# A change to a kernel

A Trainium2 kernel in raw Bass. Each change is traced through the code before it is run; then its result is given, and at the end why.

## The inputs

From the reference program:

~~~python
D_MODEL = 1024
BATCH = 1
SEQ = 256
DEPTH = 1
EPS = 1e-6
CONV_WIDTH = 4
MIX_WIDTH = 2 * D_MODEL
ATT_HEAD_DIM = 64
ATT_WIDTH = MIX_WIDTH // 4
ATT_HEADS = ATT_WIDTH // ATT_HEAD_DIM
Q_BLOCK = 128
SSD_HEAD_DIM = 64
SSD_WIDTH = MIX_WIDTH // 2
SSD_HEADS = SSD_WIDTH // SSD_HEAD_DIM
SSD_GROUPS = 2
SSD_STATE = 128
SSD_CHUNK = 128
SSD_CONV_DIM = SSD_WIDTH + 2 * SSD_GROUPS * SSD_STATE
DT_MIN = 0.001
DT_MAX = 0.1
LRU_WIDTH = MIX_WIDTH // 4
LRU_BLOCKS = 8
LRU_BLOCK_DIM = LRU_WIDTH // LRU_BLOCKS
LRU_C = 8.0
IN_SIZES = (ATT_WIDTH, ATT_WIDTH, ATT_WIDTH, ATT_WIDTH, ATT_HEADS,
            SSD_WIDTH, SSD_CONV_DIM, SSD_HEADS,
            LRU_WIDTH, LRU_WIDTH)
D_IN = sum(IN_SIZES)
DEPTH_2 = 2
MIX_WIDTH_2 = D_MODEL // 2
RET_HEAD_DIM = 128
RET_HEADS = MIX_WIDTH_2 // RET_HEAD_DIM
RET_CHUNK = 128
ROPE_BASE = 10000.0
RWKV_HEAD_DIM = 64
RWKV_HEADS = MIX_WIDTH_2 // RWKV_HEAD_DIM
DECAY_LORA = 64
AAA_LORA = 64
GATE_LORA = 128
CONV_WIDTH_2 = 3
N_GROUPS = 4
def setup_inputs(seed=0):
    out = dict(first_inputs(seed))
    for name, value in second_inputs(seed + 1).items():
        if name != "x":
            out[name + "_2"] = value
    return out
def setup_inputs(seed=0):
    import zlib
    import numpy as np
    out = dict(_drawn_inputs(seed))
    spreads = {}
    factors = {'q_norm_g': 7.177,
     'k_norm_g': 8.0,
     'ssd_conv_b': 2.712,
     'lru_b_a': 8.0,
     'lru_b_x': 8.0,
     'norm1_g_2': 4.027,
     'norm2_g_2': 4.43,
     'final_norm_g_2': 25.321,
     'b_ada_2': 3.425,
     'b_gate_2': 8.0,
     'ret_gn_g_2': 31.384,
     'rwkv_w_lora_2': 2.986,
     'rwkv_k_k_2': 200.0,
     'rwkv_k_a_2': 5.444,
     'rwkv_gn_g_2': 200.0,
     'b_router_group_2': 31.305,
     'b_router_expert_2': 21.041,
     'rwkv_w0_2': 3.062}
    for name, (base, spread) in spreads.items():
        noise = np.random.default_rng([zlib.crc32(name.encode()), seed]).standard_normal(out[name].shape)
        drawn = base * np.exp(spread * noise) if base else spread * noise
        out[name] = jnp.asarray(drawn.astype(out[name].dtype))
    for name, factor in factors.items():
        out[name] = (out[name] * factor).astype(out[name].dtype)
    return out
~~~

## The kernel

This version passes the check below. Parts that the changes do not touch are left out, as marked.

~~~python
import math
from collections import namedtuple
from contextlib import ExitStack
import numpy as np
import concourse.bass as bass
from concourse import mybir
F32 = mybir.dt.float32
I32 = mybir.dt.int32
ALU = mybir.AluOpType
ACT = mybir.ActivationFunctionType
AX = mybir.AxisListType
P = 128
S = 256
NT = S // P
D = 1024
ND = D // P
EPS = 1e-6
LAYERS = 2
A_H, A_D = 8, 64
A_W = A_H * A_D
N_A = A_W // P
# ... lines 22 to 38 left out
N_M = MW // P
# ... lines 40 to 49 left out
CHUNK = 64
# ... lines 51 to 53 left out
SLAB = 4096
CAP = 32
QUAD = P // CAP
# ... lines 57 to 60 left out
def constants():
# ... lines 62 to 64 left out
    out["ident"] = (r == c)
# ... lines 66 to 103 left out
def chain(eng, sem, past=0):
# ... lines 105 to 110 left out
class Core:
# ... lines 112 to 117 left out
    def const(self, name):
        at, n = self.columns[name]
        return self.consts[:, at:at + n]
# ... lines 121 to 126 left out
        for sem in reversed(sems):
# ... lines 128 to 140 left out
ROW_F, ROWS = 32, P
# ... lines 142 to 148 left out
FIRST_TILES = [(-1, 0, ROW_F + A_H, None)]
# ... lines 150 to 155 left out
ADA_AT = (19, 21, 23, 26, 30, 33, 36, 39, 41)
ADA_STEPS = {t: [("sum", g)] for g, t in enumerate(ADA_AT)}
ADA_STEPS |= {t + 1: [("turn", g)] for g, t in enumerate(ADA_AT)}
LATE_STEPS = [[], [], [("sum", 9)], [("turn", 9)]] + 8 * [[]] + [[("sum", 10)], [("turn", 10)]] + 4 * [[]] + [[("sum", 11)], [("turn", 11)]] + 4 * [[]]
# ... lines 160 to 166 stand in the diff
    "state_done state_copied off_done off_added spread floored exps_done masked y_done y_stored "
    "z_silu gated squared summed ssd_ln ssd_rstd ssd_ready "
    "qk_squared qk_summed qk_ln qk_rstd qk_ready logits_done peak_done probs_done peak_chain scaled turned "
    "copied_left copied_right out_done out_copied z_att_silu att_ready "
    "lru_conv lru_exp lru_gates sigmoids rate_done tanh_done a_done square_done root_done lru_chain z_lru_silu lru_ready lru_pads "
    "out_used x_summed pos_chain reduced sines layer_rows_turned mod_chain"
).split()
FirstSignals = namedtuple("FirstSignals", FIRST_SIGNALS + ["ring_loaded", "ada_loaded"])
class First:
    def __init__(self, k, sem):
        self.k, self.nc, self.sem = k, k.nc, sem
        self.made = self.taken = self.rows = 0
# ... lines 179 to 183 left out
    def fill(self, pe, tiles):
        k, nc, sem = self.k, self.nc, self.sem
        while self.made < tiles * ND:
            t, j = self.made // ND, self.made % ND
            s, c, w, half = FIRST_TILES[t]
            if j == 0:
                if s < 0:
                    pe.wait_ge(sem.dtf_loaded, 32)
                elif FIRST_TILES[t - 1][0] != s:
                    self.wait_slab(pe, s)
# ... lines 194 to 200 stand in the diff
            else:
                ins = nc.tensor.matmul(k.ps[:, t % 2, 0:w], k.u_in[:, j, half * P:(half + 1) * P], slab[:, j, c:c + w],
                                       start=j == 0, stop=j == ND - 1)
# ... lines 204 to 207 left out
    def modulate(self, pe, steps):
        k, nc, sem = self.k, self.nc, self.sem
        for kind, g in steps:
            if kind == "turn":
                pe.wait_ge(sem.ada_stored, g + 1)
                rows = k.const("ident").rearrange("p (i c) -> p i c", c=32)[:, :, 0]
                for c in range(2):
                    ins = nc.tensor.matmul(k.ps[:, 7, 4 * c:4 * c + 4], k.ada_rows[:, c * P:(c + 1) * P], rows, start=True, stop=True)
# ... lines 216 to 220 left out
            for i in range(4):
                r = slice(32 * i, 32 * i + 32)
                ins = nc.tensor.matmul(k.ps[r, 7, 0:256], k.ones[:, 0:32], k.ada_sum[:, g % 2, i * 256:(i + 1) * 256], start=True, stop=True)
            ins.then_inc(sem.ada_summed, 1)
    def take_sums(self, act, steps):
        k, nc, sem = self.k, self.nc, self.sem
        for kind, g in steps:
            if kind == "turn":
                act.wait_ge(sem.mods_turned, g + 1)
                nc.scalar.activation(k.mods[:, 8 * g:8 * g + 8].rearrange("p (i c) -> p c i", c=2),
                                     k.ps[:, 7, 0:8].rearrange("p (c i) -> p c i", i=4), ACT.Copy).then_inc(sem.mods_copied, 1)
            else:
                act.wait_ge(sem.ada_summed, g + 1)
                nc.scalar.activation(k.ada_rows[:, :], k.ps[:, 7, 0:256], ACT.Copy).then_inc(sem.ada_stored, 1)
    def scale(self, dve, rows):
        k, nc, sem = self.k, self.nc, self.sem
        while self.rows < rows:
            n = self.rows
# ... lines 239 to 252 left out
            self.rows += 1
    def store(self, act, tiles):
        k, nc, sem = self.k, self.nc, self.sem
        while self.taken < tiles:
# ... lines 257 to 266 left out
            elif t < T_Q:
                out = k.mix[:, N_A + t - T_Z, :]
# ... lines 269 to 280 left out
            nc.scalar.activation(out, src, ACT.Copy).then_inc(sem.stored, 1)
            self.taken += 1
def first_loads(k, f, block):
    nc, io, sem = k.nc, k.io, f.sem
    slabs = first_slabs(k)
    @block.sync
    def _(sp):
# ... lines 288 to 294 left out
        x_tok = io["x"][0].rearrange("(t p) d -> p t d", p=P)
        for t in range(NT):
            sp.dma_start(k.x_tok[:, t, :], x_tok[:, t, :]).then_inc(sem.x_loaded, 16)
# ... lines 298 to 302 left out
        sp.wait_ge(sem.rows_cleared, 1)
# ... lines 304 to 318 left out
def first_params(k, f, block):
    nc, io, sem = k.nc, k.io, f.sem
    tile_rows = lambda ap: ap.rearrange("(r c) -> r c", c=P)
    row = lambda name: tile_rows(io[name][0])
    taps = lambda name: io[name][0].rearrange("i (r c) -> (i r) c", c=P)
    parts = [("ssd_w", TAPS * N_C, taps("ssd_conv_w")), ("ssd_b", N_C, row("ssd_conv_b")), ("ssd_g", N_X, row("ssd_norm_g")),
             ("lru_w", TAPS * N_L, taps("lru_conv_w")), ("lru_b", N_L, row("lru_conv_b")), ("lru_b_a", N_L, row("lru_b_a")),
             ("lru_b_x", N_L, row("lru_b_x")), ("lru_lambda", N_L, row("lru_lambda")),
             ("q_norm", 1, io["q_norm_g"]), ("k_norm", 1, io["k_norm_g"])]
    at, cols, loads = ND, {"norm": k.cols[:, 0:ND]}, []
    for name, r, src in parts:
        cols[name] = k.cols[:, at:at + r]
        for c in range(0, P, src.shape[1]):
            loads.append((k.rows[at:at + r, c:c + src.shape[1]], src))
# ... lines 333 to 336 left out
    def _(dve):
# ... lines 338 to 343 left out
        nc.vector.memset(k.dec_rows[0:32, :], 0.0).then_inc(sem.rows_cleared, 1)
    @block.gpsimd
    def _(pool):
        nc.gpsimd.memset(k.w_dtf[:, :, :], 0.0).then_inc(sem.dtf_cleared, 1)
# ... lines 348 to 350 left out
        nc.gpsimd.memset(k.ones[:, :], 1.0)
        nc.gpsimd.memset(k.lru_w[:, :, :, :], 0.0).then_inc(sem.cleared, 1)
        nc.gpsimd.memset(k.xbc_raw[:, :, 0:TAPS - 1], 0.0).then_inc(sem.pads_cleared, 1)
# ... lines 354 to 367 left out
            later.append((k.w_router[:, l, :, a:a + n], io[f"w_router_{name}_2"].rearrange("l (k p) c -> l p k c", p=P)[l]))
            later.append((k.b_router[:, l, a:a + n], io[f"b_router_{name}_2"][l].rearrange("(o c) -> o c", o=1).broadcast_to([P, n])))
    f.later_loads = later
    f.n_row_loads, f.n_later_loads = len(loads) + 1, len(later)
# ... lines 372 to 377 stand in the diff
        act.dma_start(k.rows[0:ND, :], io["norm_g"][0].rearrange("(r c) -> r c", c=P)).then_inc(sem.norm_loaded, 16)
        act.wait_ge(sem.dtf_cleared, 1)
        w_in = io["w_in"][0].rearrange("(k p) c -> p k c", p=P)
        act.dma_start(k.w_dtf[:, :, 0:X_H], w_in[:, :, COL_DT:COL_DT + X_H]).then_inc(sem.dtf_loaded, 16)
        act.dma_start(k.w_dtf[:, :, ROW_F:ROW_F + A_H], w_in[:, :, COL_F:COL_F + A_H]).then_inc(sem.dtf_loaded, 16)
        act.wait_ge(sem.c_loaded, 16)
# ... lines 384 to 425 stand in the diff
    parts.append(float(np.float32(round((2 * math.pi - parts[0]) * 2 ** 21) / 2 ** 21)))
    parts.append(2 * math.pi - parts[0] - parts[1])
    magic = 1.5 * 2 ** 23
    angle, turns = k.angle, k.turns
# ... lines 430 to 433 left out
    step(nc.vector.tensor_scalar(angle[:, :], angle[:, :], k.const("inv_freq"), None, ALU.mult))
# ... lines 435 to 444 left out
def row_of(k, h, n=P):
    return k.const("ident")[0:ROWS, h:h + 1].broadcast_to([ROWS, n])
def ssd_inputs(k, f, block):
    nc, sem, cols = k.nc, f.sem, f.cols
    raw, xc, tok = k.xbc_raw, k.xc, k.tok
    head_bank = lambda b, t: 2 + 2 * b + t
    @block.tensor
    def _(pe):
        f.fill(pe, 3)
# ... lines 454 to 459 stand in the diff
        pe.wait_ge(sem.dec_done, 1)
        pe.wait_ge(sem.rows_copied, 1)
        for i, src in enumerate((k.sp_rows[0:32, 0:P], k.sp_rows[0:32, P:S], k.dec_rows[0:32, :], k.cs_rows[0:32, 0:P],
                                 k.cs_rows[0:32, P:S])):
            nc.tensor.transpose(k.ps[:, 2, i * 32:(i + 1) * 32], src, k.const("ident")[0:32, 0:32])
# ... lines 465 to 479 left out
        for g in range(X_G):
            ins = nc.tensor.transpose(k.ps[:, 5, g * P:(g + 1) * P], xc[:, N_X + g, 0:P], k.const("ident"))
        ins.then_inc(sem.b_turned, 1)
        for b in range(2):
# ... lines 484 to 490 left out
            for t in range(NT):
                for i in range(4):
                    ins = nc.tensor.transpose(k.ps[:, head_bank(b, t), i * P:(i + 1) * P], xc[:, 4 * b + i, t * P:(t + 1) * P],
                                              k.const("ident"))
            ins.then_inc(sem.x_turned, 1)
    @block.scalar
    def _(act):
# ... lines 498 to 504 left out
        nc.scalar.activation(k.dec_rows[0:X_H, :], k.cs_rows[0:X_H, 0:P], ACT.Exp, bias=k.cs_rows[0:X_H, P - 1:P], scale=-1.0
# ... lines 506 to 524 left out
    def _(dve):
        step = chain(dve, sem.sp_chain)
        n = f.n_rows
        rows = slice(0, ROW_F + A_H)
        y, e, w, w2 = (k.soft[rows, i, :] for i in range(4))
        sp = k.sp_rows[rows, :]
        dve.wait_ge(sem.small_loaded, 64)
        dve.wait_ge(sem.stored, 1)
        step(nc.vector.tensor_scalar(y, k.dtf[rows, :], k.row_p[rows, 0:1], k.row_p[rows, 1:2], ALU.add, ALU.mult))
# ... lines 534 to 541 left out
        step(nc.vector.tensor_scalar(e, sp, k.row_p[rows, 2:3], None, ALU.mult))
        for c in range(NT):
            r = slice(c * P, (c + 1) * P)
            nc.vector.tensor_tensor_scan(k.cs_rows[0:X_H, r], k.ones[0:X_H, 0:P], k.soft[0:X_H, 1, r], 0.0, ALU.mult, ALU.add)
        fr = slice(ROW_F, ROW_F + A_H)
        nc.vector.tensor_tensor_scan(k.cs_rows[fr, :], k.ones[fr, :], k.soft[fr, 1, :], 0.0, ALU.mult, ALU.add
# ... lines 548 to 565 left out
        dve.wait_ge(sem.pads_cleared, 1)
# ... lines 567 to 590 left out
def ssd_scan(k, f, block):
    nc, sem, cols = k.nc, f.sem, f.cols
    xc, tok, lm = k.xc, k.tok, k.lmat
    z = k.mix[:, N_A:N_A + N_X, :]
    spread_bank, y_bank = (6, 2), (3, 5)
    square, rstd = k.ssd_square, k.ssd_rstd
    @block.tensor
    def _(pe):
        def spread(r):
# ... lines 600 to 604 left out
            ins.then_inc(sem.spread, 1)
        pe.wait_ge(sem.cb_copied, 1)
        spread(0)
# ... lines 608 to 619 left out
        for r in range(N_X):
            if r + 1 < N_X:
                spread(r + 1)
# ... lines 623 to 640 left out
    def _(act):
# ... lines 642 to 644 left out
        for j in range(N_X):
            ins = nc.scalar.activation(xc[:, j, :], xc[:, j, :], ACT.Copy, scale=k.d_pairs[:, j:j + 1])
        ins.then_inc(sem.scaled_x, 1)
        act.wait_ge(sem.state_done, 1)
        nc.scalar.activation(k.state[:, :, :], k.ps[:, 2:4, :], ACT.Copy).then_inc(sem.state_copied, 1)
# ... lines 650 to 663 left out
        for g in range(X_G):
            act.wait_ge(sem.gated, g + 1)
            nc.scalar.activation(square[:, g, :, :], z[:, 4 * g:4 * g + 4, :], ACT.Square).then_inc(sem.squared, 1)
            f.store(act, (24, 26)[g])
        nc.scalar.preload_act_table_set("natural_log_exp_and_others")
        for g in range(X_G):
            act.wait_ge(sem.summed, g + 1)
            nc.scalar.activation(rstd[:, g, :], k.ps[:, (4, 6)[g], 0:S], ACT.Ln, bias=k.eps[:, 0:1]).then_inc(sem.ssd_ln, 1)
            act.wait_ge(sem.ssd_ln, g + 1)
            nc.scalar.activation(rstd[:, g, :], rstd[:, g, :], ACT.Exp, scale=-0.5).then_inc(sem.ssd_rstd, 1)
    @block.vector
    def _(dve):
        def floor(r):
            dve.wait_ge(sem.spread, r + 1)
# ... lines 678 to 683 left out
        f.scale(dve, 4)
# ... lines 685 to 691 left out
        for r in range(N_X):
# ... lines 693 to 697 left out
            f.scale(dve, 4 + 2 * (r + 1))
# ... lines 699 to 706 left out
        f.scale(dve, 34)
        for g in range(X_G):
            dve.wait_ge(sem.ssd_rstd, g + 1)
            for j in range(4 * g, 4 * g + 4):
                ins = nc.vector.scalar_tensor_tensor(z[:, j, :], z[:, j, :], cols["ssd_g"][:, j:j + 1], rstd[:, g, :],
                                                     ALU.mult, ALU.mult)
        ins.then_inc(sem.ssd_ready, 1)
        f.scale(dve, 48)
SPANS = ((0, 0, P), (1, P, 3 * P))
def attention(k, f, block):
    nc, sem, cols = k.nc, f.sem, f.cols
    q, kk, v, z, probs, probs_t = k.q, k.k_att, k.v, k.z_att, k.probs, k.probs_t
    flat = lambda t: t[:, :, :].rearrange("p j s -> p (j s)")
    mix = k.mix[:, 0:N_A, :]
    done = lambda j: T_V + -(-10 * (j + 1) // 6)
    @block.tensor
    def _(pe):
        for n in range(2):
# ... lines 725 to 730 left out
            for b in range(2):
                ins = nc.tensor.matmul(k.ps[:, 2 + 2 * n + b, :], k.const("mean_64"), k.qk_square[:, n, b * 512:(b + 1) * 512],
# ... lines 733 to 735 left out
        def logits(j):
# ... lines 737 to 740 left out
            for t, a, b in SPANS:
# ... lines 742 to 747 left out
                for i in range(2):
                    ins = nc.tensor.matmul(k.ps[:, 2 + i, b - P:b], k.const("ident"), k.first_const("neg_upper"),
                                           start=False, stop=True)
            ins.then_inc(sem.logits_done, 1)
        def turn_probs(j):
# ... lines 753 to 756 left out
            for i in range(2):
                for b in range(3):
                    ins = nc.tensor.transpose(k.ps[:, 4 + i, b * P:(b + 1) * P], probs[:, j % 2, i, b * P:(b + 1) * P], k.const("ident"))
            ins.then_inc(sem.turned, 1)
# ... lines 761 to 782 left out
    def _(act):
        f.store(act, T_XL)
        act.wait_ge(sem.stored, T_XL)
        for n, src in enumerate((kk, q)):
            nc.scalar.activation(k.qk_square[:, n, :], flat(src), ACT.Square).then_inc(sem.qk_squared, 1)
            f.store(act, (30, 32)[n])
        for n in range(2):
# ... lines 790 to 794 left out
            nc.scalar.activation(sq, sq, ACT.Exp, scale=-0.5).then_inc(sem.qk_rstd, 1)
        f.store(act, T_V)
        for j in range(N_A + 2):
            if j < N_A:
                for i in range(2):
                    act.wait_ge(sem.peak_done, 2 * j + i + 1)
                    for t, a, b in SPANS:
                        nc.scalar.activation(probs[:, j % 2, i, a:b], k.ps[:, 2 + i, a:b], ACT.Exp, bias=k.peak[:, j, i, t:t + 1],
                                             accum_out=k.total[:, j, i, t:t + 1]).then_inc(sem.probs_done, 1)
            if 1 <= j <= N_A:
                act.wait_ge(sem.turned, j)
                if j >= 3:
                    act.wait_ge(sem.out_done, j - 2)
                nc.scalar.activation(probs_t[:, (j - 1) % 2, 1, :], k.ps[:, 5, 0:3 * P], ACT.Copy).then_inc(sem.copied_right, 1)
            f.store(act, done(j))
    @block.vector
    def _(dve):
        step = chain(dve, sem.peak_chain)
        step(nc.vector.tensor_scalar(cols["q_norm"], cols["q_norm"], A_D ** -0.5, None, ALU.mult))
        for n, (t, gain) in enumerate(((kk, "k_norm"), (q, "q_norm"))):
            dve.wait_ge(sem.qk_rstd, n + 1)
            nc.vector.scalar_tensor_tensor(flat(t), flat(t), cols[gain], k.qk_square[:, n, :], ALU.mult, ALU.mult).then_inc(sem.qk_ready, 1)
            f.scale(dve, 48 + 2 * (n + 1))
        for j in range(N_A + 2):
# ... lines 819 to 825 left out
            if 1 <= j <= N_A:
                dve.wait_ge(sem.turned, j)
# ... lines 828 to 830 left out
            if j >= 2:
                dve.wait_ge(sem.out_done, j - 1)
                nc.vector.tensor_copy(mix[:, j - 2, :], k.ps[:, 6, 0:S]).then_inc(sem.out_copied, 1)
# ... lines 834 to 841 left out
            f.scale(dve, 52 + (j + 1) * 5)
def lru_taps(k, f, dve, i):
    nc, sem, cols = k.nc, f.sem, f.cols
# ... lines 845 to 857 left out
def modulation_turned(k, f, pe):
    nc, sem = k.nc, f.sem
    pe.wait_ge(sem.later_loaded, 16 * f.n_later_loads)
    pe.wait_ge(sem.sigmoids, 4)
    for g, n in enumerate(f.layer_rows):
        ins = nc.tensor.transpose(k.ps[:, 1, g * P:g * P + n], k.layer_rows[0:n, g, :], k.const("ident")[0:n, 0:n])
    ins.then_inc(sem.layer_rows_turned, 1)
def modulation(k, f, dve):
    nc, sem = k.nc, f.sem
# ... lines 867 to 869 left out
        ins = nc.vector.tensor_copy(k.layer_cols[:, g * P:g * P + n], k.ps[:, 1, g * P:g * P + n])
    step(ins)
    dve.wait_ge(sem.mods_copied, N_ADA)
    for l, cols in enumerate(k.cols_2):
# ... lines 874 to 876 left out
        for n, name in enumerate(("norm1", "norm2")):
            scale = mod[:, (3 * n + 1) * ND:(3 * n + 2) * ND]
            ins = nc.vector.scalar_tensor_tensor(scale, scale, 1.0, cols[name], ALU.add, ALU.mult)
    step(ins)
def lru_and_out(k, f, block):
    nc, io, sem, cols = k.nc, k.io, f.sem, f.cols
    r, gate, a, t, xc, z = k.lru_r, k.lru_gate, k.lru_a, k.lru_t, k.lru_xc, k.z_lru
    mix = k.mix
# ... lines 885 to 887 left out
    def _(pe):
# ... lines 889 to 891 left out
        for n in range(2 * N_L):
            if n == 6:
                pe.wait_ge(sem.sigmoids, 2)
            ins = nc.tensor.matmul(gate_ps(n), k.lru_w[:, n // N_L, n % N_L, :], xc[:, n % N_L, :], start=True, stop=True)
            if n % 2:
# ... lines 897 to 907 stand in the diff
            if n in ready:
                pe.wait_ge(*ready[n])
            slab = f.slab(RING_SLABS + n, D)
# ... lines 911 to 917 stand in the diff
                    ins.then_inc(sem.x_summed, 1)
            if n < 3:
                ins.then_inc(sem.out_used, 1)
            if n == 2:
                modulation_turned(k, f, pe)
    @block.scalar
    def _(act):
# ... lines 925 to 936 left out
        act.wait_ge(sem.rate_done, 1)
        nc.scalar.activation(t[:, :, :], r[:, :, :], ACT.Tanh).then_inc(sem.tanh_done, 1)
        nc.scalar.activation(a[:, :, :], r[:, :, :], ACT.Exp, scale=-1.0).then_inc(sem.a_done, 1)
        act.wait_ge(sem.square_done, 1)
# ... lines 941 to 949 stand in the diff
        sp, e, w1, w2, rate = (k.lru_small[:, i, :] for i in range(5))
        dve.wait_ge(sem.lru_exp, 2)
        log1p_steps(nc, step, sp, e, w1, w2)
        step(nc.vector.scalar_tensor_tensor(rate, rate, 0.0, sp, ALU.max, ALU.add))
        step(nc.vector.tensor_scalar(rate, rate, 8.0, None, ALU.mult))
        f.scale(dve, 86)
        dve.wait_ge(sem.z_att_silu, 1)
        dve.wait_ge(sem.out_copied, N_A)
        nc.vector.tensor_tensor(mix[:, 0:N_A, :], mix[:, 0:N_A, :], k.z_att[:, :, :], ALU.mult).then_inc(sem.att_ready, 1)
# ... lines 959 to 964 left out
        f.scale(dve, 91)
# ... lines 966 to 969 left out
        f.scale(dve, 96)
        dve.wait_ge(sem.root_done, 1)
        step(nc.vector.memset(t[:, :, 0:1], 1.0))
        step(nc.vector.tensor_tensor(gate[:, :, :], gate[:, :, :], t[:, :, :], ALU.mult))
        for j in range(N_L):
            ins = nc.vector.tensor_tensor_scan(r[:, j, :], a[:, j, :], gate[:, j, :], 0.0, ALU.mult, ALU.add)
# ... lines 976 to 984 stand in the diff
    def at(name, kb, shape, dt=F32):
        end[0] = max(end[0], kb + math.prod(shape) / 256)
        return k.nc.alloc_sbuf_tensor_at(name, [P, *shape], dt, offset=base + int(kb * 1024))
    k.u_in, k.mix = at("u", 0, [ND, S]), at("mix", 8, [MIX // P, S])
    k.ada_ring, k.ada_sum = at("ada_ring", 24, [ADA_SLOTS, ADA_ROWS, ADA_COLS]), at("ada_sum", 48, [2, ADA_COLS])
    k.x_junk = at("x_squares", 8, [NT, D])
# ... lines 991 to 993 left out
    k.ada_rows, k.rows, k.cols = at("ada_rows", 57.5, [256]), at("rows", 58.5, [P]), at("cols", 59, [P])
# ... lines 995 to 998 left out
    k.x_rstd, k.lru_small = at("x_rstd", 65.3125, [NT]), at("lru_small", 65.375, [5, N_L])
    k.peak, k.total = at("peak", 65.5, [N_A, 2, 2]), at("total", 65.5625, [N_A, 2, 2])
    k.c_silu, k.diag = at("c_silu", 65.75, [ND]), at("rstd_diagonal", 66.75, [NT, P])
# ... lines 1002 to 1020 left out
    k.x_tok = k.x[:, :, :].rearrange("p j s -> p (j s)").rearrange("p (t d) -> p t d", t=NT)
def first_block(k):
# ... lines 1023 to 1025 left out
    ring = [nc.alloc_semaphore(name=f"ring{i}_loaded") for i in range(SLOTS)]
# ... lines 1027 to 1038 left out
STEPS = QUAD * SLAB // 8
def expert_rows(io, l, g, part, first=0, count=4):
    rows = io[("w_exp_gate_2", "w_exp_up_2", "w_exp_down_2")[g % 3]][l, part, g // 3, :, first:first + count, :, :]
    return rows.rearrange("p j e c -> p (j e c)")
# ... lines 1043 to 1062 left out
IN_TILES = [(0, 0, P, None), (0, P, P, None)]
# ... lines 1064 to 1083 left out
def turn(nc, k, out, src, half, by="ident_64"):
    return nc.tensor.matmul(out, src, k.const(by)[half, :], start=True, stop=True)
class Layer:
    def __init__(self, k, l, sems):
        self.k, self.l, self.nc = k, l, k.nc
        self.sem = sems
# ... lines 1090 to 1102 left out
    def products(self, pe, upto):
        k, nc = self.k, self.nc
        while self.made < upto:
            t, j = self.made // ND, self.made % ND
            s, c, w, half = IN_TILES[t]
# ... lines 1108 to 1116 left out
            if half is None:
                ins = nc.tensor.matmul(k.ps[:, IN_BANK[t], 0:S], slab[:, j, c:c + w], k.h[:, j, :],
                                       start=j == 0, stop=j == ND - 1)
            else:
                ins = nc.tensor.matmul(k.ps[:, IN_BANK[t], 0:w], k.h[:, j, half * P:(half + 1) * P], slab[:, j, c:c + w],
# ... lines 1122 to 1127 left out
    def store(self, act, place):
        k, nc = self.k, self.nc
        for t in range(N_RW + self.taken, FILLS[place] // ND):
# ... lines 1131 to 1133 left out
            if i < 8:
                ins = nc.scalar.activation(k.p_ret[:, i, :], src, ACT.Copy)
            elif i < 10:
                ins = nc.scalar.activation(k.v_ret[:, i - 8, :], k.ps[:, IN_BANK[t], :], ACT.Copy)
            elif i < 14:
                ins = nc.scalar.activation(k.p_ret[:, 12 + i - 10, :], src, ACT.Silu)
            else:
                ins = nc.scalar.activation(k.p_conv[:, i - 14, :], src, ACT.Copy)
            ins.then_inc(self.sem.stored, 1)
            self.taken += 1
def layer_params(k):
# ... lines 1145 to 1147 left out
    for l in range(LAYERS):
        row = lambda name: tile_rows(io[name][l])
        parts = [("b_ada", 6 * ND, row("b_ada_2")), ("b_gate", 3 * ND, row("b_gate_2")),
                 ("norm1", ND, row("norm1_g_2")), ("norm2", ND, row("norm2_g_2")), ("mu", N_K, row("rwkv_mu_2")),
                 ("ret_g", N_M, row("ret_gn_g_2")), ("w0", N_M, row("rwkv_w0_2")), ("a0", N_M, row("rwkv_a0_2")),
                 ("k_k", N_M, row("rwkv_k_k_2")), ("k_a", N_M, row("rwkv_k_a_2")),
                 ("r_k", N_M, io["rwkv_r_k_2"][l].rearrange("(j h) c -> j (h c)", h=2)),
                 ("rwkv_g", N_M, row("rwkv_gn_g_2")),
# ... lines 1156 to 1169 left out
    l, sem, past, io = y.l, y.sem, y.past, k.io
# ... lines 1171 to 1238 left out
def norm_in(k, y, block):
    nc, sem, past = k.nc, y.sem, y.past
    mod = k.mod[:, y.l, :]
    @block.scalar
    def _(act):
# ... lines 1244 to 1247 left out
        nc.scalar.activation(k.rstd[:, :], k.ps[:, 2, 0:S], ACT.Ln, bias=k.eps[:, 0:1]).then_inc(sem.ln_done, 1)
        act.wait_ge(sem.ln_done, past.ln_done + 1)
        nc.scalar.activation(k.rstd[:, :], k.rstd[:, :], ACT.Exp, scale=-0.5).then_inc(sem.rstd_done, 1)
# ... lines 1251 to 1261 left out
    def _(dve):
        if y.l == 0:
            router_weights(k, y, dve)
        dve.wait_ge(sem.rstd_done, past.rstd_done + 1)
        for j in range(ND):
            nc.vector.scalar_tensor_tensor(k.h[:, j, :], k.x[:, j, :], mod[:, ND + j:ND + j + 1], k.rstd[:, :],
# ... lines 1268 to 1270 left out
def router_weights(k, y, dve):
    sem = y.sem
    by_row = lambda a, n: a.rearrange("p (j o) -> p j o", o=1).broadcast_to([P, a.shape[1], n])
    mod_8 = k.const("mod_8").rearrange("p (o c) -> p o c", o=1).broadcast_to([P, 2 * ND, ND])
# ... lines 1275 to 1277 left out
        ins = dve.tensor_tensor(k.w_shift[:, l, :, :], k.w_router[:, l, :, :], by_row(mod[:, 0:ND], N_G + N_E), ALU.mult)
    ins.then_inc(sem.shift_ready, 1)
    dve.wait_ge(sem.shift_ready, 1)
    for l in range(LAYERS):
        gain = k.mod[:, l, 4 * ND:5 * ND]
        dve.tensor_tensor(k.w_router[:, l, :, :], k.w_router[:, l, :, :], by_row(gain, N_G + N_E), ALU.mult)
def router_products(k, y, pe):
    sem = y.sem
    pe.wait_ge(sem.shift_ready, 1)
    sums = k.ps[:, 7, 0:LAYERS * (N_G + N_E)]
    rows = k.ps[:, 7, 128:128 + LAYERS * 2 * ND]
    spread = k.spread_mod[:, :, :, :].rearrange("p l (n j) c -> p (l n) j c", n=2)
    for j in range(ND):
        pe.matmul(sums, k.ones[:, 0:P], k.w_shift[:, :, j, :], start=j == 0, stop=j == ND - 1, skip_group_check=True)
    at = k.columns["by_8"][0] + P - P // ND
    for j in range(ND):
        ins = pe.matmul(rows, k.consts[:, at - P // ND * j:at - P // ND * j + P], spread[:, :, j, :], start=False,
                        stop=j == ND - 1, skip_group_check=True)
    ins.then_inc(sem.shift_done, 1)
def router_constants(k, y, dve):
    sem = y.sem
# ... lines 1299 to 1303 left out
def keep_busy(k, pe, bank, n):
    for _ in range(n):
        pe.matmul(k.ps[:, bank, 0:S], k.const("mean_d"), k.consts[:, 0:S], start=True, stop=True)
def squares(k, y, act):
    sem, past = y.sem, y.past
    for i in range(ND // 2):
# ... lines 1310 to 1312 left out
        act.activation(k.h[:, js, :], k.x[:, js, :], ACT.Square).then_inc(sem.squared, 1)
def mean_of_squares(k, y, pe):
    sem, past = y.sem, y.past
    for j in range(ND):
        if j % 2 == 0:
            pe.wait_ge(sem.squared, past.squared + j // 2 + 1)
        ins = pe.matmul(k.ps[:, 2, 0:S], k.const("mean_d"), k.h[:, j, :], start=j == 0, stop=j == ND - 1)
    ins.then_inc(sem.mean_done, 1)
def rwkv_inputs(k, y, block):
    nc, sem, past, cols = k.nc, y.sem, y.past, k.cols_2[y.l]
# ... lines 1323 to 1329 left out
    def _(pe):
# ... lines 1331 to 1346 left out
        for b in range(2):
            ins = nc.tensor.matmul(k.ps[:, 6 + b, :], k.const("sum_64"), flat(e[:, :, :])[:, b * 512:(b + 1) * 512],
# ... lines 1349 to 1353 left out
        for b in range(2):
            ins = nc.tensor.matmul(k.ps[:, 4 + b, :], k.const("sum_64"), flat(k.bonus[:, :, :])[:, b * 512:(b + 1) * 512],
# ... lines 1356 to 1369 left out
    def _(act):
        def keep(t):
            i = RW_ORDER[t]
            act.wait_ge(sem.tile_done, past.tile_done + t + 1)
            nc.scalar.activation(pf[:, i, :], k.ps[:, IN_BANK[t], 0:S], ACT.Copy, scale=k.keep[:, y.l, i:i + 1]
# ... lines 1375 to 1391 left out
        nc.scalar.activation(e[:, :, :], kh[:, :, :], ACT.Square).then_inc(sem.kk_sq, 1)
        keep(6)
        act.wait_ge(sem.g_done, past.g_done + 1)
        nc.scalar.activation(k.rwkv_gate[:, :, :], two(4), ACT.Copy).then_inc(sem.g_stored, 1)
# ... lines 1396 to 1399 left out
        nc.scalar.activation(e[:, :, :], e[:, :, :], ACT.Exp, scale=-0.5).then_inc(sem.kk_rstd, 1)
# ... lines 1401 to 1403 left out
        nc.scalar.activation(e[:, :, :], dm[:, :, :], ACT.Exp, scale=-LW_SCALE).then_inc(sem.exps, 1)
        keep(10)
        act.wait_ge(sem.used, past.used + 2)
        nc.scalar.activation(e[:, :, :], dm[:, :, :], ACT.Exp, scale=LW_SCALE).then_inc(sem.exps, 1)
# ... lines 1408 to 1410 left out
        nc.scalar.activation(e[:, :, :], dm[:, :, :], ACT.Exp, scale=LW_SCALE).then_inc(sem.exps, 1)
        nc.scalar.activation(k.chunk_ends[:, :, :], k.chunk_ends[:, :, :], ACT.Exp, scale=LW_SCALE).then_inc(sem.ends_ready, 1)
        keep(13)
    @block.vector
    def _(dve):
# ... lines 1416 to 1428 left out
        for j in range(N_M):
            ins = nc.vector.tensor_tensor_scan(cs[:, j, :], k.const("resets"), sw[:, j, :], 0.0, ALU.mult, ALU.add)
# ... lines 1431 to 1477 left out
def rwkv_chunks(k, y, block):
    nc, sem, past = k.nc, y.sem, y.past
# ... lines 1480 to 1482 left out
    every = lambda name: k.const(name).rearrange("p (o c) -> p o c", o=1).broadcast_to([P, NC * N_M, CHUNK])
# ... lines 1484 to 1605 left out
    def _(act):
# ... lines 1607 to 1611 left out
        nc.scalar.activation(kb_tok[:, :, 2, :, :].rearrange("p n j d -> p n (j d)"), k.ps[:, 6:8, 0:N_M * CHUNK],
                             ACT.Copy).then_inc(sem.kb_stored, 1)
        for n in range(len(LEVELS)):
            for g in range(2):
                act.wait_ge(sem.z_done, past.z_done + 2 * n + g + 1)
                nc.scalar.activation(z[:, 2 * g:2 * g + 2, :, :].rearrange("p c j s -> p c (j s)"),
                                     k.ps[:, 2:4, 0:N_M * CHUNK], ACT.Copy).then_inc(sem.z_stored, 1)
# ... lines 1619 to 1635 left out
    def _(pool):
        ident = k.const("ident_64").rearrange("p (o c) -> p o c", o=1).broadcast_to([P, N_M, CHUNK])
        pool.wait_ge(sem.inv_in, past.inv_in + 1)
        for c in range(NC):
            nc.gpsimd.tensor_tensor(inv[:, c, 0, :, :], inv[:, c, 0, :, :], ident, ALU.add).then_inc(sem.inv_ready, 1)
        for c in range(NC):
            pool.wait_ge(sem.inv_t_in, past.inv_t_in + c + 1)
            nc.gpsimd.tensor_tensor(inv[:, c, 1, :, :], gram[:, c, 0, :, 0, :], ident, ALU.add).then_inc(sem.inv_t_ready, 1)
    @block.vector
    def _(dve):
# ... lines 1646 to 1677 left out
        for c in range(NC):
# ... lines 1679 to 1681 left out
            if c < NC - 1:
                dve.wait_ge(sem.s_done, past.s_done + c + 1)
                scale = k.chunk_ends[:, c, :].rearrange("p (b i o) -> p b i o", b=2, o=1).broadcast_to([P, 2, 2, CHUNK])
# ... lines 1685 to 1687 left out
def rwkv_norm(k, y, block):
    nc, sem, past, cols = k.nc, y.sem, y.past, k.cols_2[y.l]
# ... lines 1690 to 1692 left out
    rstd = k.gram[:, 1, :, :, :, :].rearrange("p a b c d -> p (a b c d)")
# ... lines 1694 to 1704 left out
    def _(act):
        act.wait_ge(sem.y_stored, past.y_stored + NC)
        nc.scalar.activation(sq, y2, ACT.Square).then_inc(sem.rw_squared, 1)
        y.store(act, "mean")
        act.wait_ge(sem.rw_var, past.rw_var + 1)
        nc.scalar.activation(banks(rstd), k.ps[:, 4:6, :], ACT.Ln, bias=k.eps[:, 2:3]).then_inc(sem.rw_ln, 1)
        act.wait_ge(sem.rw_ln, past.rw_ln + 1)
        nc.scalar.activation(rstd, rstd, ACT.Exp, scale=-0.5).then_inc(sem.rw_rstd, 1)
# ... lines 1713 to 1725 left out
def retention(k, y, block):
    nc, sem, past, cols = k.nc, y.sem, y.past, k.cols_2[y.l]
    rot, tmp, sc, p = k.rot, k.rot_tmp, k.ret_scores, k.p_ret
    rows, sq, rstd = tmp[:, 0:4, :], tmp[:, 4:8, :], rot[:, 0:4, :]
# ... lines 1730 to 1760 left out
    def _(act):
# ... lines 1762 to 1764 left out
        nc.scalar.activation(banks(sq), k.ps[:, 2:4, :], ACT.Square).then_inc(sem.ret_squared, 1)
        y.store(act, "ret_out")
        act.wait_ge(sem.ret_var, past.ret_var + 1)
        nc.scalar.activation(banks(rstd), k.ps[:, 6:8, :], ACT.Ln, bias=k.eps[:, 1:2]).then_inc(sem.ret_ln, 1)
        act.wait_ge(sem.ret_ln, past.ret_ln + 1)
        nc.scalar.activation(rstd, rstd, ACT.Exp, scale=-0.5).then_inc(sem.ret_rstd, 1)
# ... lines 1771 to 1776 left out
    def _(dve):
# ... lines 1778 to 1798 left out
        nc.vector.tensor_tensor(banks(rows), k.ps[:, 2:4, :], banks(rstd), ALU.mult).then_inc(sem.ret_scaled, 1)
# ... lines 1800 to 1821 left out
def merge(k, y, block):
    nc, sem, past, cols = k.nc, y.sem, y.past, k.cols_2[y.l]
# ... lines 1824 to 1882 left out
    def _(act):
# ... lines 1884 to 1894 left out
        for b in range(2):
            act.wait_ge(sem.x_turned, past.x_turned + b + 1)
            for t in range(NT):
                ins = nc.scalar.activation(k.squares[:, b, t, :], k.ps[:, 4 + 2 * t + b, :], ACT.Square,
                                           accum_out=k.square_sums[:, b, t:t + 1])
# ... lines 1900 to 1904 left out
        nc.scalar.activation(k.token_rstd[:, :], k.token_rstd[:, :], ACT.Exp, scale=-0.5).then_inc(sem.rstd_done, 1)
# ... lines 1906 to 1931 left out
def rest_loads(k, y, sp):
    io, l, rest = k.io, y.l, y.sem.rest[y.l]
    wide = k.rest_wide
    with overflow(k, y, sp):
# ... lines 1936 to 1940 left out
        with sp.Fori(0, N_QUAD) as q:
            for i in range(QUAD):
                sp.wait_ge(rest.products, q * (2 * QUAD) + (2 * i + 2))
                for part in range(2):
                    half = [k.ring[:, n, part * SLAB // 2:(part + 1) * SLAB // 2].rearrange("p (j c) -> p j c", j=4)
                            for n in range(3)]
                    sp.dma_start(half[0], io["w_exp_gate_2"][l, part, q, :, :, i, :]).then_inc(rest.gate_loaded, 16)
                    sp.dma_start(half[1], io["w_exp_up_2"][l, part, q, :, :, i, :]).then_inc(rest.up_loaded, 16)
                    sp.dma_start(half[2], io["w_exp_down_2"][l, part, q, :, :, i, :]).then_inc(rest.down_loaded, 16)
        sp.wait_ge(rest.products, 2 * N_E + 2)
def rest_products(k, y, pe):
    nc, sem, past, rest = k.nc, y.sem, y.past, y.sem.rest[y.l]
# ... lines 1953 to 1958 left out
            ins = nc.tensor.transpose(k.ps[:, 0, t * P:(t + 1) * P], k.rest[:, t, :], k.const("ident"))
# ... lines 1960 to 1993 left out
def rest_sums(k, y, dve):
    nc, rest = k.nc, y.sem.rest[y.l]
    h2, wide, gate, gu = k.h2, k.rest_wide, k.rest_gate, k.rest_gu
    shift, gain = k.row_mod[:, y.l, 0, :], k.row_mod[:, y.l, 1, :]
# ... lines 1998 to 2018 left out
def add_experts(k, y, block):
    nc, sem, past = k.nc, y.sem, y.past
    gain = k.mod[:, y.l, 5 * ND:6 * ND]
    @block.vector
    def _(dve):
        for j in range(ND):
            dve.wait_ge(sem.sums_done, past.sums_done + j // 2 + 1)
            nc.vector.scalar_tensor_tensor(k.x[:, j, :], k.ps[:, 4 + j // 2, j % 2 * S:(j % 2 + 1) * S],
                                           gain[:, j:j + 1], k.x[:, j, :], ALU.mult, ALU.add).then_inc(sem.x_updated, 1)
def router(k, y, block):
    nc, sem, past = k.nc, y.sem, y.past
# ... lines 2030 to 2041 left out
        both = mask[:, :, :].rearrange("p t e -> p (t e)")
# ... lines 2043 to 2051 left out
    def _(act):
        act.wait_ge(sem.rstd_done, past.rstd_done + 2)
        for b in range(2):
            for t in range(NT):
                c = slice(b * 512 // ND, (b + 1) * 512 // ND)
                ins = nc.scalar.activation(h2_tok[:, t, :, c],
                                           k.ps[:, 4 + 2 * t + b, :].rearrange("p (c j) -> p j c", j=ND), ACT.Copy,
                                           scale=k.token_rstd[:, t:t + 1])
        ins.then_inc(sem.tokens_copied, 1)
    @block.vector
    def _(dve):
# ... lines 2063 to 2072 left out
        dve.wait_ge(sem.rstd_done, past.rstd_done + 2)
# ... lines 2074 to 2103 left out
        ins = dve.tensor_tensor(k.pick[:, q % 2, t, :, :], slot, number, ALU.is_equal)
    ins.then_inc(y.sem.picked, 1)
def router_rest(k, y, dve):
    nc, sem, past = k.nc, y.sem, y.past
# ... lines 2108 to 2126 left out
def experts(k, y, block):
    nc, sem, past, l = k.nc, y.sem, y.past, y.l
    rows, act_buf, gu, gu_t, y_rows = k.gathered, k.silu_rows, k.gu, k.gu_t, k.y_rows
# ... lines 2130 to 2132 left out
    shift, gain = k.row_mod[:, l, 0, :], k.row_mod[:, l, 1, :]
    @block.tensor
    def _(pe):
# ... lines 2136 to 2149 left out
        def step_of_four(bank, left, half, at, j, last, back=0):
            rows = half[:, (j - back) * STEPS:(j - back + 1) * STEPS].rearrange("p (e c) -> p e c", e=QUAD)
# ... lines 2152 to 2164 left out
                ins = nc.tensor.transpose(k.ps[:, 2, t * P:(t + 1) * P], picks[:, q % 2, t, :], k.const("ident"))
            ins.then_inc(sem.scatter_turned, 1)
        def scatter_rows(q, tiles):
            for j in tiles:
                if j % 4 == 0:
                    pe.wait_ge(sem.y_rows_stored, past.y_rows_stored + 2 * q + j // 4 + 1)
                ins = nc.tensor.matmul(k.ps[:, 4 + j // 2, j % 2 * S:(j % 2 + 1) * S], y_rows[:, j, :],
                                       scatter[:, q % 2, :], start=q == 0 and j % 2 == 0, stop=q == N_QUAD - 1,
                                       skip_group_check=True)
# ... lines 2174 to 2178 left out
        for q in range(N_QUAD):
# ... lines 2180 to 2184 left out
            for half, ready in enumerate((sem.rows_left, sem.rows_right)):
                loaded(3 * q, half)
                pe.wait_ge(ready, (past.rows_left, past.rows_right)[half] + q + 1)
                if q == 0 and half == 0:
                    for j in range(2):
                        step_of_four(0, rows[:, 0, :, :], halves[0][0], 0, j, False).then_inc(sem.first_steps_used, 1)
# ... lines 2191 to 2194 left out
                four(0, rows[:, q % 2, :, :], halves[0][half], 4 * half, half == 1).then_inc(sem.halves_used, 1)
            for half in range(2):
                loaded(3 * q + 1, half)
                four(1, rows[:, q % 2, :, :], halves[1][half], 4 * half, half == 1).then_inc(sem.halves_used, 1)
# ... lines 2199 to 2204 left out
                ins = nc.tensor.transpose(k.ps[:, 0, f * P:(f + 1) * P], gu_cols[:, f, :], k.const("ident"))
# ... lines 2206 to 2208 left out
            if q == 0:
                pe.wait_ge(sem.spare_loaded[l], 16)
                loaded(2, 0)
                for j in range(4):
                    half = k.spare_slot if j == 0 else group_slot(k, 2)
# ... lines 2214 to 2235 left out
    def _(act):
# ... lines 2237 to 2248 left out
        for q in range(N_QUAD):
# ... lines 2250 to 2262 left out
            nc.scalar.activation(out[:, 0:512], k.ps[:, 1, :], ACT.Copy).then_inc(sem.y_rows_stored, 1)
            act.wait_ge(sem.halves_used, past.halves_used + 6 * q + 6)
            nc.scalar.activation(out[:, 512:D], k.ps[:, 0, :], ACT.Copy).then_inc(sem.y_rows_stored, 1)
# ... lines 2266 to 2412 left out
def finish(k, y, block):
    nc, io, sem, past = k.nc, k.io, y.sem, y.past
    gain = k.cols_2[0]["final"]
    cols = lambda b: slice(b * 512, (b + 1) * 512)
    @block.scalar
    def _(act):
        squares(k, y, act)
        act.wait_ge(sem.mean_done, past.mean_done + 1)
        nc.scalar.activation(k.rstd[:, :], k.ps[:, 2, 0:S], ACT.Ln, bias=k.eps[:, 0:1]).then_inc(sem.ln_done, 1)
        act.wait_ge(sem.ln_done, past.ln_done + 1)
        nc.scalar.activation(k.rstd[:, :], k.rstd[:, :], ACT.Exp, scale=-0.5).then_inc(sem.rstd_done, 1)
        for b in range(2):
            act.wait_ge(sem.final_turned, b + 1)
            nc.scalar.activation(k.y_tok[:, 1, cols(b)], k.ps[:, 6 + b, :], ACT.Copy).then_inc(sem.final_right, 1)
# ... lines 2427 to 2438 left out
    def _(dve):
        dve.wait_ge(sem.rstd_done, past.rstd_done + 1)
# ... lines 2441 to 2459 left out
        k.ones = k.sb("ones", [P, S])
        k.x = k.sb("x", [P, ND, S])
        k.mods = k.sb("mods", [P, LAYERS * 6 * ND])
        k.rstd = k.sb("rstd", [P, S])
        k.ps = ctx.enter_context(nc.psum_tensor("ps", [P, 8, 512], F32))
# ... lines 2465 to 2476 left out
def kernel(**inputs):
# ... lines 2478 to 2491 left out
    io = {name: nc.dram_tensor(f"in_{name}", a.shape, mybir.dt.from_np(a.dtype), kind="ExternalInput").ap()
          for name, a in arrays.items()}
    io["out"] = nc.dram_tensor("out", (1, S, D), F32, kind="ExternalOutput").ap()
    io["expert_weights"] = nc.dram_tensor("expert_weights", (N_E, S), F32, kind="Internal").ap()
# ... lines 2496 to 2498 left out
~~~

## The check

Each version is built for the chip and then run in the instruction-level simulator with its race detector on. The run must end, and the outputs must be finite and agree with the reference within bounds. A version can fail by a data race, a semaphore race, a deadlock, NaN or inf, wrong values, a read of memory that it has not written, or a refusal by the build. The simulator fills memory that was never written with NaN and refuses most reads of bytes that still belong to an earlier tile. The race detector takes semaphore waits and drains, with what follows from them, as order. Queue order serves between TensorE's matmuls and transposes, except in the row-tile case below; on another engine it does not order a compute instruction's write after an earlier compute instruction's read, whatever the distance. It also counts as data races, when nothing orders them, two engines on one PSUM bank and 32-partition quadrant, reads included; two matmuls from different row tiles of one tiling mode into one bank and quadrant; and two Pool instructions in which different Q7 cores both read or both write the same 16 partitions, the cores being counted from each operand's start partition. A wait on an engine's compute instruction covers its earlier compute instructions. Most reads of SBUF or PSUM bytes last written under another tensor's name are refused, padding included.

## Change 1, to the kernel above

~~~diff
--- before.py
+++ after.py
@@ -160,7 +160,7 @@
 ada_steps = lambda t: ADA_STEPS[t] if t in ADA_STEPS else []
 FIRST_SIGNALS = (
     "x_loaded ident_loaded consts_loaded dtf_loaded norm_loaded c_loaded rows_loaded small_loaded later_loaded "
-    "cleared rows_cleared dtf_cleared pads_cleared x_squared rstd_ln rstd_done diag_done gain_turned gain_copied u_turned u_left u_right "
+    "cleared rows_cleared dtf_cleared pads_cleared x_squared rstd_ln rstd_done diag_done gain_turned gain_copied u_turned rstd_spread rstd_kept u_ready x_kept "
     "c_done rows_turned rows_copied tile_done stored ada_step ada_summed ada_stored mods_turned mods_copied "
     "sp_neg sp_exp rate_exp sp_chain scans_done dec_exp dec_done dt_turned dt_copied ncs_done "
     "grow_turned grow_done cb_done cb_copied b_turned b_copied conv silu x_turned x_copied scaled_x "
@@ -194,7 +194,7 @@
                 if t >= 2:
                     pe.wait_ge(sem.stored, t - 1)
             if t == 0:
-                pe.wait_ge((sem.u_left, sem.u_right)[j % 2], j // 2 + 1)
+                pe.wait_ge(sem.u_ready, j + 1)
             slab = k.w_dtf if s < 0 else self.slab(s, 512)
             if half is None:
                 ins = nc.tensor.matmul(k.ps[0:w, t % 2, 0:S], slab[:, j, c:c + w], k.u_in[:, j, :], start=j == 0, stop=j == ND - 1)
@@ -372,6 +372,8 @@
 def first_norm(k, f, block):
     nc, io, sem = k.nc, k.io, f.sem
     gain = k.cols[:, 0:ND]
+    turned = lambda j: k.ps[:, 2 + j % 6, j // 6 * S:(j // 6 + 1) * S]
+    spread = k.ps[:, 4, S:2 * S]
     @block.scalar
     def _(act):
         act.dma_start(k.c_raw[:, :], io["c_2"][0].rearrange("(p j) -> p j", j=ND)).then_inc(sem.c_loaded, 16)
@@ -384,42 +386,49 @@
         act.wait_ge(sem.cleared, 1)
         nc.scalar.activation(k.c_silu[:, :], k.c_raw[:, :], ACT.Silu).then_inc(sem.c_done, 1)
         nc.scalar.preload_act_table_set("natural_log_exp_and_others")
-        for t in range(NT):
-            act.wait_ge(sem.x_loaded, 16 * NT)
-            ins = nc.scalar.activation(k.x_junk[:, t, :], k.x_tok[:, t, :], ACT.Square, accum_out=k.x_rstd[:, t:t + 1])
-        ins.then_inc(sem.x_squared, 1)
-        act.wait_ge(sem.x_squared, 1)
+        act.wait_ge(sem.x_loaded, 16 * NT)
+        nc.scalar.activation(k.x_junk[:, 0, :], k.x_tok[:, 0, :], ACT.Square, accum_out=k.x_rstd[:, 0:1]).then_inc(sem.x_squared, 1)
+        act.wait_ge(sem.x_squared, NT)
         nc.scalar.activation(k.x_rstd[:, :], k.x_rstd[:, :], ACT.Ln, bias=k.eps[:, 0:1], scale=1.0 / D).then_inc(sem.rstd_ln, 1)
         act.wait_ge(sem.rstd_ln, 1)
         nc.scalar.activation(k.x_rstd[:, :], k.x_rstd[:, :], ACT.Exp, scale=-0.5).then_inc(sem.rstd_done, 1)
-        act.wait_ge(sem.gain_copied, 1)
-        for j in range(1, ND, 2):
-            act.wait_ge(sem.u_turned, j + 1)
-            nc.scalar.activation(k.u_in[:, j, :], k.ps[:, j, 0:S], ACT.Copy, scale=gain[:, j:j + 1]).then_inc(sem.u_right, 1)
+        act.wait_ge(sem.rstd_spread, 1)
+        nc.scalar.activation(k.rstd[:, :], spread, ACT.Copy).then_inc(sem.rstd_kept, 1)
+        act.wait_ge(sem.u_turned, ND)
+        for j in range(ND):
+            nc.scalar.activation(k.x[:, j, :], turned(j), ACT.Copy).then_inc(sem.x_kept, 1)
     @block.tensor
     def _(pe):
         pe.wait_ge(sem.ident_loaded, 16)
         pe.wait_ge(sem.norm_loaded, 16)
-        nc.tensor.transpose(k.ps[:, 7, 0:ND], k.rows[0:ND, :], k.const("ident")[0:ND, 0:ND]).then_inc(sem.gain_turned, 1)
-        pe.wait_ge(sem.gain_copied, 1)
-        pe.wait_ge(sem.diag_done, 1)
+        nc.tensor.transpose(k.ps[:, 5, S:S + ND], k.rows[0:ND, :], k.const("ident")[0:ND, 0:ND]).then_inc(sem.gain_turned, 1)
+        pe.wait_ge(sem.x_loaded, 16 * NT)
         for j in range(ND):
             for t in range(NT):
-                ins = nc.tensor.matmul(k.ps[:, j, t * P:(t + 1) * P], k.x_tok[:, t, j * P:(j + 1) * P], k.diag[:, t, :],
-                                       start=True, stop=True)
+                ins = nc.tensor.transpose(turned(j)[:, t * P:(t + 1) * P], k.x_tok[:, t, j * P:(j + 1) * P], k.const("ident"))
             ins.then_inc(sem.u_turned, 1)
+        pe.wait_ge(sem.cleared, 1)
+        pe.wait_ge(sem.diag_done, 1)
+        for t in range(NT):
+            ins = nc.tensor.matmul(spread[:, t * P:(t + 1) * P], k.ones[:, 0:P], k.diag[:, t, :], start=True, stop=True)
+        ins.then_inc(sem.rstd_spread, 1)
     @block.vector
     def _(dve):
         dve.wait_ge(sem.gain_turned, 1)
-        nc.vector.tensor_copy(gain, k.ps[:, 7, 0:ND]).then_inc(sem.gain_copied, 1)
+        nc.vector.tensor_copy(gain, k.ps[:, 5, S:S + ND]).then_inc(sem.gain_copied, 1)
+        dve.wait_ge(sem.x_loaded, 16 * NT)
+        nc.vector.scalar_tensor_tensor(k.x_junk[:, 1, :], k.x_tok[:, 1, :], 1.0, k.x_tok[:, 1, :], ALU.mult, ALU.mult,
+                                       accum_out=k.x_rstd[:, 1:2]).then_inc(sem.x_squared, 1)
         dve.wait_ge(sem.rstd_done, 1)
         for t in range(NT):
             ins = nc.vector.tensor_scalar(k.diag[:, t, :], k.const("ident"), k.x_rstd[:, t:t + 1], None, ALU.mult)
         ins.then_inc(sem.diag_done, 1)
         dve.wait_ge(sem.gain_copied, 1)
-        for j in range(0, ND, 2):
-            dve.wait_ge(sem.u_turned, j + 1)
-            nc.vector.tensor_scalar(k.u_in[:, j, :], k.ps[:, j, 0:S], gain[:, j:j + 1], None, ALU.mult).then_inc(sem.u_left, 1)
+        dve.wait_ge(sem.u_turned, ND)
+        dve.wait_ge(sem.rstd_kept, 1)
+        for j in range(ND):
+            nc.vector.scalar_tensor_tensor(k.u_in[:, j, :], turned(j), gain[:, j:j + 1], k.rstd[:, :], ALU.mult, ALU.mult
+                                           ).then_inc(sem.u_ready, 1)
 def rotation_tables(k, f, dve):
     nc, sem = k.nc, f.sem
     parts = [6.28125]
@@ -454,6 +463,7 @@
         n = f.n_rows
         pe.wait_ge(sem.consts_loaded, 32)
         pe.wait_ge(sem.rows_loaded, 16 * f.n_row_loads)
+        pe.wait_ge(sem.x_kept, ND)
         nc.tensor.transpose(k.ps[:, 2, 0:n], k.rows[0:n, :], k.const("ident")[0:n, 0:n]).then_inc(sem.rows_turned, 1)
         f.fill(pe, 8)
         pe.wait_ge(sem.scans_done, 1)
@@ -897,11 +907,6 @@
                 ins.then_inc(sem.lru_gates, 1)
             if n == 5:
                 pe.wait_ge(sem.out_copied, N_A)
-                for j in range(ND):
-                    for half in range(NT):
-                        nc.tensor.matmul(k.ps[:, 3 + j // 2, j % 2 * S + half * P:j % 2 * S + (half + 1) * P],
-                                         k.x_tok[:, half, j * P:(j + 1) * P], k.const("ident"),
-                                         start=j % 2 == 0 and half == 0, stop=False, skip_group_check=True)
         ready = {0: (sem.ssd_ready, 1), 2: (sem.att_ready, 1), 3: (sem.lru_ready, 1)}
         for n, row in enumerate(OUT_ROWS):
             f.wait_slab(pe, RING_SLABS + n)
@@ -911,7 +916,8 @@
             for j in range(ND):
                 for m in range(4):
                     ins = nc.tensor.matmul(k.ps[:, 3 + j // 2, j % 2 * S:(j % 2 + 1) * S], slab[:, m, j * P:(j + 1) * P],
-                                           mix[:, 4 * row + m, :], start=False, stop=n == 3 and m == 3, skip_group_check=True)
+                                           mix[:, 4 * row + m, :], start=n == 0 and m == 0 and j % 2 == 0,
+                                           stop=n == 3 and m == 3, skip_group_check=True)
                 if n < 3:
                     f.modulate(pe, LATE_STEPS[n * ND + j])
                 if n == 3 and j % 2:
@@ -941,9 +947,6 @@
         nc.scalar.activation(t[:, :, :], t[:, :, :], ACT.Sqrt).then_inc(sem.root_done, 1)
         for step in LATE_STEPS[ND:]:
             f.take_sums(act, step)
-        for b in (1, 3):
-            act.wait_ge(sem.x_summed, b + 1)
-            nc.scalar.activation(k.x[:, 2 * b:2 * b + 2, :].rearrange("p j s -> p (j s)"), k.ps[:, 3 + b, :], ACT.Copy)
     @block.vector
     def _(dve):
         step = chain(dve, sem.lru_chain)
@@ -976,9 +979,10 @@
         step(ins)
         nc.vector.tensor_tensor(mix[:, N_A + N_X:, :], r[:, :, :], z[:, :, :], ALU.mult).then_inc(sem.lru_ready, 1)
         modulation(k, f, dve)
-        for b in (0, 2):
+        for b in range(ND // 2):
+            x = k.x[:, 2 * b:2 * b + 2, :].rearrange("p j s -> p (j s)")
             dve.wait_ge(sem.x_summed, b + 1)
-            nc.vector.tensor_copy(k.x[:, 2 * b:2 * b + 2, :].rearrange("p j s -> p (j s)"), k.ps[:, 3 + b, :])
+            nc.vector.tensor_tensor(x, k.ps[:, 3 + b, :], x, ALU.add)
 def first_memory(k):
     base = (k.nc.sbuf_base + 31) // 32 * 32
     end = [0]
~~~

### Trace

1. Hunks in order.
   - FIRST_SIGNALS: `u_left u_right` are replaced by `rstd_spread rstd_kept u_ready x_kept`.
   - `fill`: for t == 0 the wait becomes `sem.u_ready, j + 1`.
   - `first_norm`: new views `turned(j)` (banks 2 to 7, then the second halves of banks 2 and 3) and `spread` (bank 4, columns 256:512). The squares are split between ScalarE (t=0) and VectorE (t=1). x is transposed unscaled, rstd is spread by a ones matmul, ScalarE keeps x in `k.x`, and VectorE forms `k.u_in`. The gain goes to bank 5, columns 256:264.
   - `ssd_inputs`: an added wait on `x_kept, ND` before a transpose into bank 2.
   - `lru_and_out`: the residual identity matmuls into banks 3 to 6 go. `start` moves to n == 0, m == 0, even j. The ScalarE copies of banks 4 and 6 to `k.x` go, and VectorE adds all four banks into `k.x`.

2. Signal names. Is an old name still waited on? `u_left` and `u_right` were incremented in the two removed loops and waited on in `fill`, which now waits on `u_ready`. VectorE increments `u_ready` eight times and the waits run from 1 to 8, so no printed user is left behind.

3. Squares. `x_squared` is raised once by ScalarE and once by VectorE, and ScalarE waits for NT = 2. The value 2 needs both increments, so only one set can meet the wait. The two outputs, `x_junk[:, 0]` and `[:, 1]`, and the two accumulator columns are disjoint. The VectorE operands are in SBUF, with an immediate 1.0 as scalar, which is legal for that engine. Whether `accum_out` is accepted on this builder call, the Trainium skill does not say; nothing printed refuses it.

4. Wait cycle. ScalarE Exp raises `rstd_done`; VectorE makes `diag` and raises `diag_done`; TensorE does the spread matmuls and raises `rstd_spread`; ScalarE copies to `k.rstd` and raises `rstd_kept`; VectorE proceeds. TensorE's transposes need only `x_loaded` and the earlier loads. `cleared` comes from Pool's memsets, with `k.ones` before the increment. The chain has no cycle.

5. The gain in bank 5. TensorE writes `k.ps[:, 5, S:S + ND]` and raises `gain_turned`. VectorE then runs `nc.vector.tensor_copy(gain, k.ps[:, 5, S:S + ND])` and raises `gain_copied`. Does TensorE wait for that copy before it next writes bank 5? The old `pe.wait_ge(sem.gain_copied, 1)` is removed. TensorE's next wait is `pe.wait_ge(sem.x_loaded, 16 * NT)`, raised by the SP loads. Then j = 0, 1, 2 go to banks 2, 3, 4, and j = 3 goes to 2 + 3 = bank 5, columns 0:256, on all partitions. Columns differ from 256:264, but bank and quadrants are the same. No printed wait puts the VectorE read before that write. Lines 288 to 294 of SP are left out, so an order through `x_loaded` cannot be wholly excluded from them; the printed lines show none. The next place is independent of those lines.

6. The two consumers of `turned(j)`. ScalarE runs:
   `act.wait_ge(sem.u_turned, ND)` and then, for j = 0..7, `nc.scalar.activation(k.x[:, j, :], turned(j), ACT.Copy).then_inc(sem.x_kept, 1)`.
   VectorE runs:
   `dve.wait_ge(sem.u_turned, ND)`, `dve.wait_ge(sem.rstd_kept, 1)` and then, for j = 0..7, `scalar_tensor_tensor(k.u_in[:, j, :], turned(j), ...)` with `u_ready`.
   First trip: both read bank 2, columns 0:256, partitions 0 to 127. Middle trip j = 4: both read bank 6. Last trip j = 7: both read bank 3, columns 256:512.
   Does anything order the pairs? VectorE's `rstd_kept` is raised by the ScalarE copy of `spread`, which stands before the ScalarE loop, so it orders nothing inside it. ScalarE has no wait on `u_ready`; VectorE has none on `x_kept`. The first `x_kept` wait is on TensorE in `ssd_inputs`, after both loops. The eight pairs are therefore unordered, and both streams are released at about the same moment.
   The Trainium skill's PSUM page states that ScalarE and VectorE on one bank and 32-partition quadrant at once is a collision, read against read included; the check counts that as a data race. In the old code ScalarE took odd j and VectorE even j, each j in its own bank, so the pair did not exist. This is a fault on printed lines alone.

7. The spread in bank 4. TensorE writes columns 256:512 after `diag_done`; `turned(2)` lies in columns 0:256. `start=True` clears bits, not data, so `turned(2)` survives. ScalarE reads the spread after `rstd_spread`, and VectorE reads bank 4 only after `rstd_kept`. ScalarE's own read of `turned(2)` follows its spread copy. That bank adds no TensorE conflict.

8. Overwriting `k.x`. `k.x_tok` is a view of `k.x`, so ScalarE's stores destroy the token-major x. Earlier readers: the ScalarE square and the VectorE square, both covered by `x_squared` at 2; the TensorE transposes, covered by `u_turned` at 8. The residual matmuls that read `x_tok` in `lru_and_out` are gone. Values stay right.

9. Bank 2 afterwards. The `rows_turned` transpose follows `x_kept` at 8 and, through `fill` at t = 0, `u_ready` at 8. Both readers have finished before TensorE writes.

10. Output sums. At n = 0, j = 0, m = 0 `start` clears bank 3 and overwrites columns 0:256. At j = 1, m = 0, `start` is false on cleared bits, so it overwrites columns 256:512. Pairs j = 2..7 repeat that in banks 4 to 6. Later rows accumulate. `pe.wait_ge(sem.out_copied, N_A)` at n == 5 still stands before these. VectorE waits `x_summed, b + 1` and adds PSUM (one PSUM input) to `k.x` in place, giving x plus the product in the channel-major layout that ScalarE stored. Arithmetic is sound.

11. Weighing. Values, waits and accumulation flags trace clean. Two PSUM bank conflicts stand: the VectorE gain copy against the TensorE transpose j = 3 in bank 5, and the ScalarE and VectorE reads of the same `turned(j)` in banks 2 to 7. The bank 5 pair is met first in program order; the second needs no unseen line and is unordered on every schedule. The forecast is a data race reported in `first_norm`. The remaining doubt is a builder refusal of `accum_out` or a laxer treatment of read pairs.

Verdict before the run: it fails with a data race (chance of passing: 4 in 100).

### Result

The version failed with a data race.

~~~text
PsumBankConflict: PSUM bank conflict (core 0): DVE READ(ps) and the earlier PE WRITE(ps) both use PSUM bank 5, partitions 0-31, and nothing orders them: the earlier instruction is PE instruction #9 and engine DVE is only synchronized with PE instructions through #1.
Prior Instruction I-353 :  PE Matmult out=[dt.float32@ps_set+2688:[[4096, 128], [1, 128]]] in=[dt.float32@constants_1_set:[[3097, 128], [1, 128]], dt.float32@x_4_set+1408:[[2048, 128], [1, 128]]] start_tensor_calc=True stop_tensor_calc=True is_transpose=True tile_size=(128, 128) tile_position=(0, 0)  update:S[u_turned]++1
Current Instruction I-369 : DVE TensorCopy wait:S[gain_turned]>=1 out=[dt.float32@cols_58_set:[[128, 128], [1, 8]]] in=[dt.float32@ps_set+2816:[[4096, 128], [1, 8]]]  update:S[gain_copied]++1
  Fil
~~~

## Trying a fix

Step 5 found it: I-353 is the PE transpose for j = 3, writing ps+2688 in bank 5; I-369 is the DVE gain copy from ps+2816. The repair restores the `gain_copied` wait. For step 6's unordered readers VectorE waits for `x_kept` at ND, the full count since banks 2 and 3 serve twice.

~~~diff
--- before.py
+++ after.py
@@ -404,4 +404,5 @@
         nc.tensor.transpose(k.ps[:, 5, S:S + ND], k.rows[0:ND, :], k.const("ident")[0:ND, 0:ND]).then_inc(sem.gain_turned, 1)
         pe.wait_ge(sem.x_loaded, 16 * NT)
+        pe.wait_ge(sem.gain_copied, 1)
         for j in range(ND):
             for t in range(NT):
@@ -427,4 +428,5 @@
         dve.wait_ge(sem.u_turned, ND)
         dve.wait_ge(sem.rstd_kept, 1)
+        dve.wait_ge(sem.x_kept, ND)
         for j in range(ND):
             nc.vector.scalar_tensor_tensor(k.u_in[:, j, :], turned(j), gain[:, j:j + 1], k.rstd[:, :], ALU.mult, ALU.mult
~~~

TensorE now enters bank 5 again only after the gain copy, and VectorE reads `turned(j)` only after all eight ScalarE reads. Neither wait closes a cycle: the gain copy needs only `gain_turned`, and VectorE raises `diag_done` before it waits for `x_kept`. The main remaining risk is whether `accum_out` of `scalar_tensor_tensor` adds the squares; left-out users of `k.x` or `k.rstd` are a smaller one. A pass is likely. Chance of passing: 77 in 100.

The patched version passed the check.

The run bears out the two waits taken together and, by passing, that `accum_out` gives values within the bounds; the patched version was not run on a chip. It cures both pairs together; neither wait was tested alone. Given up is the overlap between ScalarE's copies to `k.x` and VectorE's loop for `k.u_in`. `rstd_kept` is now implied by `x_kept`. Another place for the first wait is just before the j = 3 transposes.

## Why change 1 failed

The deciding rule, from the check and the Trainium skill's PSUM page, goes by bank and 32-partition quadrant, so disjoint columns do not help, and two reads on different engines count too. Before the change, `pe.wait_ge(sem.gain_copied, 1)` stood ahead of the products, and ScalarE took odd j and VectorE even j, each in its own bank. On a chip, that page says a TensorE write overlapping a VectorE read raises `PSUM_COLLISION` and mostly gives wrong read data, so harm is possible whenever the two overlap.

The trace in hindsight. The forecast was right, and step 5 decided it. Step 5 left open whether unseen SP lines gave an order through `x_loaded`; the message settles that they did not. The second fault, of step 6, is not in the message, and no run shows it alone; the patched version orders that pair too. It passed with `accum_out` on the VectorE call, so the builder doubt of step 3 closes.

To carry over. When a change moves PSUM results to new banks, adds a reader or removes a wait, list for each bank and quadrant every engine that touches it, and find what orders each pair of accesses on different engines, by semaphore waits or drains, directly or through another engine, even for disjoint columns and for two reads.
